# A change to a kernel

A Trainium2 kernel in raw Bass. Each change is traced through the code before it is run; then its result is given, and at the end why.

## The inputs

From the reference program:

~~~python
D_MODEL = 2048
BATCH = 1
SEQ = 512
DEPTH = 1
CHUNK = 64
N_MEM = 256
EPS = 1e-6
DSA_HEADS = 8
DSA_HEAD_DIM = 128
DSA_LATENT = 256
IDX_HEADS = 8
IDX_DIM = 64
TOPK_MAX = 256
Q_BLOCK = 128
ML_HEADS = 4
ML_QK_DIM = 128
ML_V_DIM = 256
CONV_W = 4
D_MIX = DSA_HEADS * DSA_HEAD_DIM + ML_HEADS * ML_V_DIM
IN_SIZES = (
    DSA_HEADS * DSA_HEAD_DIM,
    DSA_LATENT,
    IDX_HEADS * IDX_DIM,
    IDX_DIM,
    IDX_HEADS,
    ML_HEADS * ML_QK_DIM,
    ML_HEADS * ML_QK_DIM,
    ML_HEADS * ML_V_DIM,
    ML_HEADS,
    ML_HEADS,
    ML_HEADS * ML_V_DIM,
)
D_IN = sum(IN_SIZES)
X_HEADS = 4
X_HEAD_DIM = D_MODEL // X_HEADS
N_GROUPS = 4
EXP_PER_GROUP = 8
N_EXPERTS = N_GROUPS * EXP_PER_GROUP
TOPK_IN_GROUP = 2
D_EXPERT = 512
MOE_BLOCK = 128
kernel_name = "hybrid_dsa_mlstm_hiermoe_layer"
~~~

The reference program's inputs, by name, type and shape:

~~~text
x: float32 [1, 512, 2048]
mem: float32 [1, 256, 2048]
norm_mix_g: float32 [1, 2048]
w_in: float32 [1, 2048, 4944]
kv_norm_g: float32 [1, 256]
k_idx_norm_g: float32 [1, 64]
w_uk: float32 [1, 256, 8, 128]
w_uv: float32 [1, 256, 8, 128]
conv_w: float32 [1, 4, 1024]
conv_b: float32 [1, 1024]
gate_b: float32 [1, 8]
ml_norm_g: float32 [1, 1024]
w_out: float32 [1, 2048, 2048]
norm_x_g: float32 [1, 2048]
mem_norm_g: float32 [1, 2048]
w_cq: float32 [1, 2048, 2048]
w_ckv: float32 [1, 2048, 4096]
w_co: float32 [1, 2048, 2048]
norm_ffn_g: float32 [1, 2048]
w_group: float32 [1, 2048, 4]
b_group: float32 [1, 4]
w_router: float32 [1, 2048, 32]
b_router: float32 [1, 32]
w_gate: float32 [1, 32, 2048, 512]
w_up: float32 [1, 32, 2048, 512]
w_down: float32 [1, 32, 512, 2048]
final_norm_g: float32 [2048]
~~~

## The kernel

This version passes the check below. Parts that the changes do not touch are left out, as marked.

~~~python
from contextlib import ExitStack
import numpy as np
import concourse.bass as bass
from concourse import mybir
F32 = mybir.dt.float32
F32R = mybir.dt.float32r
I32 = mybir.dt.int32
U32 = mybir.dt.uint32
ALU = mybir.AluOpType
ACT = mybir.ActivationFunctionType
AX = mybir.AxisListType
P = 128
EPS = 1e-6
T, D = 512, 2048
TT = T // P
# ... lines 16 to 26 left out
G, EG = 4, 8
NE = G * EG
F = 512
FT = F // P
BLOCK = 64
MAX_MORE = (2 * T - 1) // BLOCK
NB = NE + MAX_MORE
# ... lines 34 to 40 left out
def layer(nc, x, mem, norm_mix_g, w_in, kv_norm_g, k_idx_norm_g, w_uk, w_uv, conv_w, conv_b, gate_b,
          ml_norm_g, w_out, norm_x_g, mem_norm_g, w_cq, w_ckv, w_co, norm_ffn_g, w_group, b_group,
          w_router, b_router, w_gate, w_up, w_down, final_norm_g, out):
    with ExitStack() as ctx:
        def at(name, shape, off_kb, dt=F32):
            return nc.alloc_sbuf_tensor_at(name, shape, dt, offset=BASE + int(off_kb * KB))
        def sem(name):
            return ctx.enter_context(nc.semaphore(name))
# ... lines 49 to 83 left out
        x_res = at("x_res", [P, TT, D], 136)
# ... lines 85 to 109 left out
        r_log_t = at("r_log_t", [64, T], 172)
        fin_gain = at("fin_gain", [P, D], 174)
        y_back = [at(f"y_back{t}", [P, 2, D], 16 * t) for t in range(TT)]
# ... lines 113 to 121 left out
        ident = small("ident", [P, P])
# ... lines 123 to 140 left out
        psd = [ctx.enter_context(nc.psum_tensor(f"psd{m}", [P, 512], F32)) for m in range(4)]
        psx = [ctx.enter_context(nc.psum_tensor(f"psx{m}", [P, 512], F32)) for m in range(4)]
        low[0] = 198.0
        before = small("before", [P, P])
# ... lines 145 to 154 left out
        iota_b = small("iota_b", [1, MAX_MORE])
        r_bias = small("r_bias", [P, G + NE])
        more_i = small("more_i", [1, MAX_MORE + 1], I32)
        g_log8 = small("g_log8", [P, TT, 8])
        assert low[0] <= 204.0, low
        low[0] = 128.0
        r_log = small("r_log", [P, TT, G + NE])
# ... lines 162 to 164 left out
        g_oh = small("g_oh", [P, TT, G])
        g_exp = small("g_exp", [P, TT, G])
        g_sum = small("g_sum", [P, TT])
        e_mul = small("e_mul", [P, TT, G, EG])
# ... lines 169 to 186 left out
        more_end = small("more_end", [P, NE])
# ... lines 188 to 195 left out
        more_f = small("more_f", [1, MAX_MORE + 1])
        more_cmp = small("more_cmp", [1, MAX_MORE, NE])
# ... lines 198 to 215 left out
        dve_own = sem("dve_own")
# ... lines 217 to 231 left out
            "pt_done", "pt_out", "pv_done", "ol_out_a", "ol_out_d", "o_done", "o_hi", "o_lo"))
        g_turned, g_abs, g_ln, g_sumd, g_em, g_pick, g_tok, g_tok_out = (sem(s) for s in (
            "g_turned", "g_abs", "g_ln", "g_sumd", "g_em", "g_pick", "g_tok", "g_tok_out"))
        c_turned, c_out, conv_done, silu_done = (sem(s) for s in (
            "c_turned", "c_out", "conv_done", "silu_done"))
        m_row, m_exp, m_sel, m_qk, m_p, m_pv, m_den, m_hs, m_sq, m_norm, m_turned, m_hi, m_lo = (
            sem("m_" + s) for s in ("row", "exp", "sel", "qk", "p", "pv", "den", "hs", "sq", "norm",
                                    "turned", "hi", "lo"))
        xl_done, xl_max, x_exp, x_prob, xt_done, xt_out, xo_done, xo_hi, xo_lo = (
            sem(s) for s in ("xl_done", "xl_max", "x_exp", "x_prob", "xt_done", "xt_out", "xo_done",
                             "xo_hi", "xo_lo"))
        r_land, r_done, r_out, r_back, r_chose, r_neg, r_exp, r_rank, r_row, none_land, slot_store, slot_land = (
            sem(s) for s in ("r_land", "r_done", "r_out", "r_back", "r_chose", "r_neg", "r_exp", "r_rank",
                             "r_row", "none_land", "slot_store", "slot_land"))
        more_done, route_consts = sem("more_done"), sem("route_consts")
        e_land = [sem(f"e_land{r}") for r in range(6)]
        e_hi_done, e_lo_done, e_used = sem("e_hi_done"), sem("e_lo_done"), sem("e_used")
        xg_zero, xg_land, xg_turned, xt_high, xg_out = (sem(s) for s in (
            "xg_zero", "xg_land", "xg_turned", "xt_high", "xg_out"))
        he_silu, he_done, he_turned, he_split_a, he_split_d, y_out_a, y_out_d, y_store = (sem(s) for s in (
            "he_silu", "he_done", "he_turned", "he_split_a", "he_split_d", "y_out_a", "y_out_d", "y_store"))
# ... lines 253 to 259 stand in the diff
        SEGS = [("misc", 1, MISC), ("head_t", 5, 512), ("head_n", 4, 512), ("out", 4, 512),
                ("cq", 4, 512), ("k", 4, 512), ("v", 4, 512), ("co", 4, 512)]
        first = {}
        blocks = 0
        for name, n, _ in SEGS:
            first[name] = blocks
            blocks += n
        SEG_N = {name: n for name, n, _ in SEGS}
        SEG_W = {name: w for name, _, w in SEGS}
        NEXT = {a[0]: b[0] for a, b in zip(SEGS, SEGS[1:])}
        w_in_v = w_in[0].rearrange("(k p) n -> p k n", p=P)
        ckv_v = w_ckv[0].rearrange("(k p) n -> p k n", p=P)
        SEG_SRC = {
            "misc": (w_in_v, 0), "head_t": (w_in_v, MISC), "head_n": (w_in_v, MISC + 5 * 512),
            "out": (w_out[0].rearrange("(k p) n -> p k n", p=P), 0),
            "cq": (w_cq[0].rearrange("(k p) n -> p k n", p=P), 0),
            "k": (ckv_v, 0), "v": (ckv_v, D),
            "co": (w_co[0].rearrange("(k p) n -> p k n", p=P), 0),
        }
        NORM_AT = {"mix": 0, "x": 4, "mem": 8, "ffn": 10}
        SQ_AT = {"out": 1, "x": 1, "co": 1 + 4 * TT, "ffn": 1 + 4 * TT}
        NORM_N = {"mix": 4, "x": 4, "mem": 2, "ffn": 4}
# ... lines 282 to 288 left out
        def _(sp):
# ... lines 290 to 335 left out
            sp.dma_start(x_res[:, :, :], x[0].rearrange("(t p) d -> p t d", p=P)).then_inc(res_land, 16)
# ... lines 337 to 349 left out
            sp.dma_start(w_r[:, :, 0:G], w_group[0].rearrange("(k p) g -> p k g", p=P)).then_inc(r_land, 16)
            sp.dma_start(w_r[:, :, G:G + NE], w_router[0].rearrange("(k p) g -> p k g", p=P)).then_inc(r_land, 16)
            sp.dma_start(r_bias[:, 0:G], b_group[0:1, :].to_broadcast([P, G])).then_inc(r_land, 16)
            sp.dma_start(r_bias[:, G:G + NE], b_router[0:1, :].to_broadcast([P, NE])).then_inc(r_land, 16)
# ... lines 354 to 358 left out
                one_e = slice(e, e + 1) if isinstance(e, int) else bass.ds(e, 1)
                if r < 8:
                    w, q = (w_gate, w_up)[r // 4][0], r % 4
                    src = w[one_e].rearrange("e (p k) f -> p (e k) f", k=KT)[:, 4 * q:4 * q + 4, :]
                    dst = e_raw[r % 6][:, :].rearrange("p (k f) -> p k f", k=4)
                else:
                    src = w_down[0][one_e].rearrange("e f d -> (e f) d")[P * (r - 8):P * (r - 7), :]
                    dst = e_raw[r % 6][:, :]
                sp.dma_start(dst, src).then_inc(e_land[r % 6], 16)
            def expert(b, e):
                for r in range(12):
                    sp.wait_ge(e_lo_done, b * 12 + (r - 5))
                    expert_piece(e, r)
            def store_rows(t):
                sp.wait_ge(n_xs, NORM_AT["ffn"] + t + 1)
                sp.dma_start(h_rows[t * P:(t + 1) * P, :], ffn_xs[t % 2][:, :]).then_inc(h_store[t % 2], 16)
            for r in range(6):
                expert_piece(0, r)
                if r < TT:
                    store_rows(r)
            for r in range(6, 9):
                sp.wait_ge(e_lo_done, r - 5)
# ... lines 381 to 386 stand in the diff
                expert_piece(0, r)
            with sp.Fori(1, NE) as e:
                expert(e, e)
            sp.wait_ge(more_done, 1)
            n_more = sp.value_load(more_i[0:1, MAX_MORE:MAX_MORE + 1], min_val=0, max_val=MAX_MORE)
            with sp.If(n_more > 0):
                with sp.Fori(0, MAX_MORE) as b:
                    with sp.If(n_more > b):
                        expert(b + NE, sp.value_load(more_i[0:1, bass.ds(b, 1)], min_val=0, max_val=NE - 1))
            sp.wait_ge(experts_done, 1)
            for t in range(TT):
                sp.dma_start(y_back[t][:, :, :],
                             y_rows.rearrange("(k t p) d -> t p k d", k=2, p=P)[t]).then_inc(back_land[t], 16)
            for t in range(TT):
                sp.wait_ge(f_out, t + 1)
                sp.dma_start(out[0, t * P:(t + 1) * P, :], fin_o[t % 2][:, :]).then_inc(f_store[t % 2], 16)
            for r in range(2):
                sp.wait_ge(f_store[r], 16 * TT // 2)
        @block.gpsimd
        def _(pool):
            pool.memset(ident[:, :], 0.0).then_inc(pool_own, 1)
            pool.memset(ones_col[:, :], 1.0).then_inc(consts, 1)
            pool.wait_ge(pool_own, 1)
            pool.affine_select(out=ident[:, :], in_=ident[:, :], compare_op=ALU.not_equal, fill=1.0, base=0,
# ... lines 411 to 415 left out
            for n in range(4 * ML_H):
                pool.wait_ge(m_exp, n + 1)
                w = w_exp[n % 2][:, 0:P]
                pool.affine_select(out=w, in_=w, compare_op=ALU.is_ge, fill=0.0, base=0,
# ... lines 420 to 424 left out
            pool.memset(w_r[:, :, G + NE:64], 0.0).then_inc(pool_own, 1)
# ... lines 426 to 432 left out
            pool.iota(iota_b[:, :], [[1, MAX_MORE]], base=0, channel_multiplier=0,
# ... lines 434 to 438 left out
            pool.memset(g_log8[:, :, :], NEG).then_inc(pool_own, 1)
# ... lines 440 to 469 left out
                pool.wait_ge(put_copied, b + 1)
                wait_alone(pool, y_out_a, b * 2 + 2, slot_land, 16)
                pool.wait_ge(y_out_d, b * 2 + 2)
                pool.indirect_dma_start(
                    out=y_rows[:, :], out_offset=bass.IndirectOffsetOnAxis(ap=put_idx[:, 1:2], axis=0),
                    in_=y_sb[:, :], in_offset=None,
                    bounds_check=2 * T - 1, oob_is_err=False).then_inc(y_store, 16)
            pool.wait_ge(xg_zero, 1)
            take(0)
            take(1)
            put(0)
            with pool.Fori(1, NE - 1) as b:
                take(b + 1)
                put(b)
            put(NE - 1)
            pool.wait_ge(more_done, 1)
            n_more = pool.value_load(more_i[0:1, MAX_MORE:MAX_MORE + 1], min_val=0, max_val=MAX_MORE)
            with pool.If(n_more > 0):
                with pool.Fori(0, MAX_MORE) as b:
                    with pool.If(n_more > b):
                        take(b + NE)
# ... lines 491 to 496 stand in the diff
                base, n, w = first[name], SEG_N[name], SEG_W[name]
                hi, lo = (mem_hi, mem_lo) if name in ("k", "v") else (act_hi, act_lo)
                def one(i):
                    b = base + i
                    for j in range(8):
                        pe.wait_ge(lo_done, b * 8 + (j + 1))
                        for m in range(4):
                            for kk in range(2):
                                kt = 2 * j + kk
                                if kt == 0 and not (isinstance(b, int) and b == 0):
                                    pe.wait_ge(bank_free[m], b)
                                wh, wl = w_hi[j % 2][:, kk, :], w_lo[j % 2][:, kk, :]
                                if mode == "features":
                                    o = psd[m][:, 0:n_tok]
                                    c = slice(P * m, P * m + P)
                                    pairs = [(wh[:, c], hi[:, kt, 0:n_tok]), (wh[:, c], lo[:, kt, 0:n_tok]),
                                             (wl[:, c], hi[:, kt, 0:n_tok])]
                                elif mode == "tokens":
                                    o = psd[m][:, 0:w]
                                    c = slice(P * m, P * m + P)
                                    pairs = [(hi[:, kt, c], wh[:, 0:w]), (hi[:, kt, c], wl[:, 0:w]),
                                             (lo[:, kt, c], wh[:, 0:w])]
                                else:
                                    o = psd[m][:, 0:256]
# ... lines 521 to 535 left out
            def turn_norm(name, src, tiles=None):
                for t in tiles or range(NORM_N[name]):
                    pe.wait_ge(n_xs, NORM_AT[name] + t + 1)
                    for g in range(4):
# ... lines 540 to 542 left out
                        for k in range(4):
                            kt = 4 * g + k
                            ins = pe.transpose(psx[g][:, P * k:P * k + P], src[t % 2][:, kt * P:kt * P + P], ident[:, :])
# ... lines 546 to 552 left out
            for c in range(CT):
                for t in range(TT):
                    ins = pe.transpose(psx[c][:, P * t:P * t + P], c_kv[:, t, P * c:P * c + P], ident[:, :])
                ins.then_inc(k_turned, 1)
            for t in range(TT):
                ins = pe.transpose(psx[2][:, P * t:P * t + P], k_idx_n[:, t, :], ident[:, :])
# ... lines 559 to 561 left out
            pe.transpose(psx[3][:, 0:nr], conv_rows[:, :], ident[0:nr, 0:nr]).then_inc(c_turned, 1)
            for b in range(4):
# ... lines 564 to 569 left out
                for h in range(2):
                    for c in range(CT):
                        d0 = (2 * b + h) * DSA_D
                        ins = pe.transpose(psx[b][:, DSA_C * h + P * c:DSA_C * h + P * c + P],
                                           w_uk_raw[:, c, d0:d0 + DSA_D], ident[:, :])
# ... lines 575 to 587 left out
            for g in range(2):
                for t in range(TT):
                    ins = pe.transpose(psx[g][0:ML_H, P * t:P * t + P],
                                       misc[:, t, MISC - 8 + 4 * g:MISC - 4 + 4 * g], ident[:, :])
# ... lines 592 to 595 left out
            for t in range(TT):
                pe.transpose(psx[2][:, 4 * t:4 * t + 4], rows[4][:, P * t:P * t + P], ident[0:ML_H, 0:ML_H])
                ins = pe.transpose(psx[2][:, 16 + 4 * t:20 + 4 * t], rows[6][:, P * t:P * t + P], ident[0:ML_H, 0:ML_H])
# ... lines 599 to 624 left out
            def turn(i, h):
# ... lines 626 to 631 left out
                for k in range(i + 1):
                    ins = pe.transpose(psd[2 + h % 2][:, P * k:P * k + P], prob[n % 3][:, P * k:P * k + P], ident[:, :])
                ins.then_inc(pt_done, 1)
            def values(i, g):
# ... lines 636 to 639 left out
                for c in range(CT):
                    for k in range(i + 1):
                        ins = pe.matmul(psd[c][:, :], c_kv[:, k, P * c:P * c + P],
# ... lines 643 to 645 left out
            def outputs(i):
# ... lines 647 to 650 left out
                for g in range(2):
                    for h in range(4):
                        for c in range(CT):
                            hh = 4 * g + h
                            ins = pe.matmul(psd[2 + g][:, P * h:P * h + P], w_uv_s[:, c, DSA_D * hh:DSA_D * hh + DSA_D],
# ... lines 656 to 673 left out
            for h in range(ML_H):
# ... lines 675 to 688 left out
                for i in range(TT):
                    o = psd[i // 2][:, 256 * (i % 2):256 * (i % 2) + 256]
# ... lines 691 to 693 left out
                    for j in range(i + 1):
                        ins = pe.matmul(psd[2 + h % 2][:, i:i + 1], p_ml[:, j, P * i:P * i + P], ones_col[:, :],
# ... lines 696 to 699 left out
            for f in range(8):
                if f >= 4:
                    pe.wait_ge(m_lo, f - 3)
                for t in range(TT):
                    ins = pe.transpose(psx[f % 4][:, P * t:P * t + P], hs[:, t, P * f:P * f + P], ident[:, :])
# ... lines 705 to 724 left out
            def x_turn(n):
# ... lines 726 to 728 left out
                for m in range(MT):
                    ins = pe.transpose(psx[3][:, P * m:P * m + P], xp[n % 3][:, P * m:P * m + P], ident[:, :])
                ins.then_inc(xt_done, 1)
            def x_values(h):
                pe.wait_ge(xt_out, TT * h + TT)
                for d in range(4):
                    if h:
                        pe.wait_ge(xo_lo, 4 * (h - 1) + d + 1)
                    for m in range(MT):
                        c = X_D * h + P * d
                        ins = pe.matmul(psd[d][:, :], x_v[:, m, c:c + P], xp_t[:, h % 2, m, :],
# ... lines 740 to 742 left out
            x_logits(1)
            for n in range(X_H * TT):
                if n + 2 < X_H * TT:
                    x_logits(n + 2)
                x_turn(n)
                if n and n % TT == 0:
                    x_values(n // TT - 1)
            x_values(X_H - 1)
            pe.wait_ge(xo_lo, 16)
            dense("co", "tokens")
            def route(t):
                pe.wait_ge(n_lo, 4 * (NORM_AT["ffn"] + t + 1))
                for kt in range(KT):
                    ins = pe.matmul(psd[t][0:64, 0:P], w_r[:, kt, :], h_t[:, kt, P * t:P * t + P],
                                    start=(kt == 0), stop=(kt == KT - 1))
                ins.then_inc(r_done, 1)
            turn_norm("ffn", ffn_xs, (0, 1))
            pe.wait_ge(r_land, 4 * 16)
            pe.wait_ge(route_consts, 2)
            for t in range(TT):
                route(t)
                if t + 2 < TT:
# ... lines 765 to 771 stand in the diff
                    ins = pe.matmul(psx[0][:, NE * t:NE * t + NE], before[:, :] if s == t else ones_sq[:, :],
                                    chose[:, s, :], start=(s == 0), stop=(s == t))
            for s in range(TT):
                ins = pe.matmul(psx[1][:, 0:NE], ones_sq[:, :], chose[:, s, :], start=(s == 0), stop=(s == TT - 1))
            ins.then_inc(r_rank, 1)
            def turn_rows(b):
                wait_alone(pe, xg_land, b * 16 + 16, consts, 2)
                for k in range(KT):
                    ins = pe.transpose(psx[2 + k // 8][:, BLOCK * (k % 8):BLOCK * (k % 8) + BLOCK],
                                       xg[:, k:D:KT], ident[0:BLOCK, 0:BLOCK])
                ins.then_inc(xg_turned, 1)
            def passes(o, x_hi, x_lo, w_hi_, w_lo_, start, stop):
                pe.matmul(o, x_hi, w_hi_, start=start, stop=False)
                pe.matmul(o, x_hi, w_lo_, start=False, stop=False)
                return pe.matmul(o, x_lo, w_hi_, start=False, stop=stop)
            def gate_up(b):
                pe.wait_ge(xg_out, b * 2 + 2)
                for r in range(8):
                    u, q = r // 4, r % 4
                    pe.wait_ge(e_lo_done, b * 12 + (r + 1))
                    for k in range(4):
                        c = slice(512 * k, 512 * k + 512)
# ... lines 794 to 796 left out
            def down(b):
                wait_alone(pe, he_done, b + 1, consts, 2)
                for f in range(FT):
                    ins = pe.transpose(psx[0][:, BLOCK * f:BLOCK * f + BLOCK], he[:, P * f:P * f + P], ident[0:BLOCK, 0:BLOCK])
# ... lines 801 to 806 left out
                for f in range(FT):
                    r = 8 + f
                    pe.wait_ge(e_lo_done, b * 12 + (r + 1))
                    for m in range(4):
                        c = slice(512 * m, 512 * m + 512)
                        ins = passes(psd[m][0:BLOCK, :], he_hi[:, f, :], he_lo[:, f, :], e_hi[r % 3][:, c],
# ... lines 813 to 824 left out
            pe.wait_ge(more_done, 1)
            n_more = pe.value_load(more_i[0:1, MAX_MORE:MAX_MORE + 1], min_val=0, max_val=MAX_MORE)
            with pe.If(n_more > 0):
                with pe.Fori(0, MAX_MORE) as b:
# ... lines 829 to 833 left out
        def _(act):
# ... lines 835 to 887 left out
            def part_squares(name):
                def go(i):
                    for m in range(TT):
# ... lines 891 to 894 left out
                        act.activation(sq_part_junk[:, :], x_res[:, m, c], ACT.Square, accum_out=part).then_inc(q_sq, 1)
# ... lines 896 to 910 left out
            dense("misc", lambda i, m: act.activation(misc[:, m, :], psd[m][:, 0:MISC], ACT.Copy))
# ... lines 912 to 922 left out
            dense("head_t", lambda i, m: act.activation(proj_t[:, bass.ds(i * 4 + m, 1) if not isinstance(i, int) else
                                                               slice(4 * i + m, 4 * i + m + 1), :], psd[m][:, :], ACT.Copy))
# ... lines 925 to 939 left out
            def head_n_out(i, m):
                return act.activation(proj_n[:, m, 512 * i:512 * i + 512], psd[m][:, :], ACT.Copy if i < 2 else ACT.Sigmoid)
# ... lines 942 to 968 left out
            def turned(i, h):
# ... lines 970 to 973 left out
                act.activation(prob_t[:, 0:i + 1, h % 4, :],
                               psd[2 + h % 2][:, 0:P * (i + 1)].rearrange("p (k q) -> p k q", k=i + 1),
                               ACT.Copy).then_inc(pt_out, 1)
            def latent_out(i, g):
# ... lines 978 to 980 left out
                act.activation(o_lat[:, 0, 4 * g:4 * g + 4, :], psd[0][:, :].rearrange("p (h q) -> p h q", h=4),
                               ACT.Copy).then_inc(ol_out_a, 1)
            q_out(0)
            for i in range(TT):
# ... lines 985 to 995 left out
                for g in range(2):
                    act.wait_ge(o_done, 2 * i + g + 1)
                    act.activation(act_hi[:, 4 * g:4 * g + 4, P * i:P * i + P],
                                   psd[2 + g][:, :].rearrange("p (h q) -> p h q", h=4), ACT.Copy).then_inc(o_hi, 1)
# ... lines 1000 to 1010 left out
            for h in range(ML_H):
# ... lines 1012 to 1014 left out
                for i in range(TT):
                    act.activation(hs[:, i, ML_V * h:ML_V * h + ML_V], psd[i // 2][:, 256 * (i % 2):256 * (i % 2) + 256],
# ... lines 1017 to 1036 left out
            dense("cq", lambda i, m: act.activation(x_q[:, slice(4 * i + m, 4 * i + m + 1) if isinstance(i, int) else
                                                        bass.ds(i * 4 + m, 1), :], psd[m][:, :], ACT.Copy),
# ... lines 1039 to 1041 left out
            dense("k", lambda i, m: act.activation(x_k[:, slice(4 * i + m, 4 * i + m + 1) if isinstance(i, int) else
                                                       bass.ds(i * 4 + m, 1), :], psd[m][:, 0:N_MEM], ACT.Copy))
            def v_out(i, m):
                c = 256 * (m % 2)
                c = slice(512 * i + c, 512 * i + c + 256) if isinstance(i, int) else bass.ds(i * 512 + c, 256)
                return act.activation(x_v[:, m // 2, c], psd[m][:, 0:256], ACT.Copy)
            dense("v", v_out)
            def x_soft(n):
# ... lines 1050 to 1052 left out
                act.activation(xp[n % 3][:, :], psx[n % 3][:, 0:N_MEM], ACT.Exp, scale=float(X_D) ** -0.5,
# ... lines 1054 to 1061 left out
            def x_out(h):
                for d in range(4):
                    k = 4 * h + d
                    act.wait_ge(xo_done, k + 1)
                    act.activation(act_hi[:, k, :], psd[d][:, :], ACT.Copy).then_inc(xo_hi, 1)
# ... lines 1067 to 1088 left out
            for t in range(TT):
                act.wait_ge(r_done, t + 1)
                act.activation(r_log_t[:, P * t:P * t + P], psd[t][0:64, 0:P], ACT.Copy).then_inc(r_out, 1)
            for t in range(TT):
                act.wait_ge(r_neg, 1)
                act.activation(g_exp[:, t, :], r_log[:, t, 0:G], ACT.Exp, bias=neg_m[:, 0, t:t + 1],
# ... lines 1095 to 1105 left out
            def expert(b, ahead):
# ... lines 1107 to 1114 left out
                               ACT.Copy).then_inc(he_split_a, 1)
                e_split(b, 10)
                if ahead:
                    rows_out(b + 1)
                for r in range(11, 15 if ahead else 12):
                    e_split(b, r)
                act.wait_ge(put_copied, b + 1)
                act.wait_ge(e_used, b * 12 + 12)
                for m in (0, 2):
                    act.activation(y_sb[:, 512 * m:512 * m + 512], psd[m][0:BLOCK, :], ACT.Copy,
                                   scale=put_idx[:, 2:3].bitcast(F32)).then_inc(y_out_a, 1)
            rows_out(0)
            with act.Fori(0, NE - 1) as b:
                expert(b, True)
            expert(NE - 1, False)
            act.wait_ge(more_done, 1)
            n_more = act.value_load(more_i[0:1, MAX_MORE:MAX_MORE + 1], min_val=0, max_val=MAX_MORE)
            with act.If(n_more > 0):
                with act.Fori(0, MAX_MORE) as b:
                    with act.If(n_more > b):
                        for r in range(3):
                            e_split(b + NE, r)
# ... lines 1137 to 1143 stand in the diff
                root(t, 1)
        @block.vector
        def _(dve):
            own = [0]
            def link(ins):
                own[0] += 1
                ins.then_inc(dve_own, 1)
                dve.wait_ge(dve_own, own[0])
            def split(name, i, j):
                b = first[name] + i
                w = SEG_W[name] if j < 8 else SEG_W[NEXT[name]] if SEG_N[name] == 1 or isinstance(i, int) else SEG_W[name]
                dve.wait_ge(hi_done, b * 8 + (j + 1))
                dve.tensor_tensor(w_lo[j % 2][:, :, 0:w], w_raw[j % 4][:, :, 0:w], w_hi[j % 2][:, :, 0:w].bitcast(F32),
                                  ALU.subtract).then_inc(lo_done, 1)
            def dense(name, evac, banks=lambda i: (1, 3), beside=None, before_last=None):
                base, n = first[name], SEG_N[name]
                def one(i, top):
                    for j in range(2, min(top, 9)):
                        split(name, i, j)
                        if beside is not None:
                            beside(i, j - 2)
                    for m in banks(i):
# ... lines 1166 to 1184 left out
            def rstd(c0, n, inv):
                roots[0] += 1
                var, r, t = stats[:, 1, c0:c0 + n], stats[:, 2, c0:c0 + n], stats[:, 3, c0:c0 + n]
                dve.tensor_scalar(var, stats[:, 0, c0:c0 + n], inv, EPS, ALU.mult, ALU.add).then_inc(n_var, 1)
# ... lines 1189 to 1192 left out
                link(dve.tensor_scalar(t, t, -0.5, 1.5, ALU.mult, ALU.add))
# ... lines 1194 to 1212 left out
            def norm(name, dst, g, lo, n_gain):
                base = NORM_AT[name]
                dve.wait_ge(q_sq, SQ_AT[name] + 4 * TT)
                link(dve.tensor_reduce(stats[:, 0, 0:TT], sq_part[:, :, :], AX.X, ALU.add))
                rstd(0, TT, 1.0 / D)
                dve.wait_ge(gain_land, 16 * n_gain)
                scale(x_res[:, 0, :], dst, g, 0)
                for t in range(TT):
                    if t + 1 < TT:
# ... lines 1222 to 1225 left out
                        scale(x_res[:, t + 1, :], dst, g, t + 1)
# ... lines 1227 to 1241 left out
            dense("misc", lambda i, m: dve.tensor_copy(misc[:, m, :], psd[m][:, 0:MISC]))
            dve.wait_ge(k_sq, 8)
            rstd(0, 8, 1.0 / DSA_C)
            dve.tensor_scalar(idx_w[:, :, :], misc[:, :, DSA_C + IDX_D:DSA_C + IDX_D + IDX_H],
                              float(IDX_H * IDX_D) ** -0.5, None, ALU.mult).then_inc(consts, 1)
# ... lines 1247 to 1254 left out
            dense("head_t", lambda i, m: dve.tensor_copy(proj_t[:, one_of(i, m), :], psd[m][:, :]))
# ... lines 1256 to 1261 left out
            for n in range(3 * IDX_H):
# ... lines 1263 to 1268 left out
                else:
                    dve.wait_ge(score_done, n)
                    dve.scalar_tensor_tensor(chosen[i][:, :], relu_dot[n % 2][:, 0:s], idx_w[:, i, h:h + 1],
                                             chosen[i][:, :], ALU.mult, ALU.add).then_inc(score_done, 1)
# ... lines 1273 to 1285 left out
            def gates_in():
                dve.wait_ge(g_turned, 2)
                dve.wait_ge(const_land, 5 * 16)
                link(dve.tensor_scalar(rows[0][:, :], psx[0][0:ML_H, :], gate_i[:, :], None, ALU.add))
                link(dve.tensor_scalar(rows[1][:, :], psx[1][0:ML_H, :], gate_f[:, :], None, ALU.add))
# ... lines 1291 to 1293 left out
            def gates_summed():
                dve.wait_ge(g_ln, 1)
                link(dve.scalar_tensor_tensor(rows[1][:, :], rows[1][:, :], 0.0, rows[2][:, :], ALU.min, ALU.subtract))
                link(dve.tensor_tensor_scan(rows[3][:, :], r_ones[:, :], rows[1][:, :], 0.0, ALU.mult, ALU.add))
                link(dve.tensor_tensor(rows[4][:, :], rows[0][:, :], rows[3][:, :], ALU.subtract))
                link(dve.tensor_tensor_scan(rows[5][:, :], r_ones[:, :], rows[4][:, :], 0.0, ALU.mult, ALU.max))
                dve.tensor_tensor(rows[6][:, :], rows[3][:, :], rows[5][:, :], ALU.add).then_inc(g_sumd, 1)
            def convolved(f):
# ... lines 1302 to 1305 left out
                link(dve.tensor_scalar(dst, src, tap(3), tap(4), ALU.mult, ALU.add))
                for j in (2, 1):
                    s = 3 - j
                    link(dve.scalar_tensor_tensor(dst[:, s:T], src[:, 0:T - s], tap(j), dst[:, s:T], ALU.mult, ALU.add))
                dve.scalar_tensor_tensor(dst[:, 3:T], src[:, 0:T - 3], tap(0), dst[:, 3:T], ALU.mult,
                                         ALU.add).then_inc(conv_done, 1)
# ... lines 1312 to 1319 left out
            dense("head_n", lambda i, m: dve.tensor_copy(proj_n[:, m, 512 * i:512 * i + 512], psd[m][:, :]),
# ... lines 1321 to 1335 left out
            def masked(i, h):
# ... lines 1337 to 1341 left out
                dve.tensor_tensor_reduce(out=prob[n % 3][:, 0:s], in0=psx[h % 4][:, 0:s],
                                         in1=bias0[:, :] if i == 0 else chosen[i][:, :], scale=float(DSA_D) ** -0.5,
                                         scalar=-3.0e38, op0=ALU.add, op1=ALU.max,
# ... lines 1345 to 1354 left out
            def latent_out(i, g):
# ... lines 1356 to 1358 left out
                dve.tensor_copy(o_lat[:, 1, 4 * g:4 * g + 4, :],
                                psd[1][:, :].rearrange("p (h q) -> p h q", h=4)).then_inc(ol_out_d, 1)
            q_out(0)
            for i in range(TT):
# ... lines 1363 to 1373 left out
                for g in range(2):
                    dve.wait_ge(o_hi, 2 * i + g + 1)
                    a = (slice(None), slice(4 * g, 4 * g + 4), slice(P * i, P * i + P))
                    dve.tensor_tensor(act_lo[a], psd[2 + g][:, :].rearrange("p (h q) -> p h q", h=4),
                                      act_hi[a].bitcast(F32), ALU.subtract).then_inc(o_lo, 1)
            dve.tensor_copy(pick_row[:, :, :], ident[0:ML_H, 0:ML_H].unsqueeze(2).to_broadcast([ML_H, ML_H, P])).then_inc(g_pick, 1)
            dve.wait_ge(g_tok_out, 2)
            def weigh(h):
                for j in range(TT):
# ... lines 1383 to 1387 left out
                    dve.scalar_tensor_tensor(p_ml[:, j, P * j:T], psx[2 + n % 2][:, 0:T - P * j], float(ML_K) ** -0.5,
                                             w_exp[n % 2][:, 0:T - P * j], ALU.mult, ALU.mult).then_inc(m_p, 1)
            for h in range(ML_H):
                weigh(h)
                dve.wait_ge(m_pv, 4 * h + 4)
                den = psd[2 + h % 2][:, 0:TT]
# ... lines 1394 to 1409 left out
            def add_res(i, m):
                c = slice(512 * i, 512 * i + 512) if isinstance(i, int) else bass.ds(i * 512, 512)
                return dve.tensor_tensor(x_res[:, m, c], psd[m][:, :], x_res[:, m, c], ALU.add)
# ... lines 1413 to 1422 left out
            dense("cq", lambda i, m: dve.tensor_copy(x_q[:, one_of(i, m), :], psd[m][:, :]), before_last=mem_normed)
            for t in range(MT):
                turned_tile("mem", t, (mem_hi, mem_lo))
            dense("k", lambda i, m: dve.tensor_copy(x_k[:, one_of(i, m), :], psd[m][:, 0:N_MEM]))
            def v_out(i, m):
                c = 256 * (m % 2)
                c = slice(512 * i + c, 512 * i + c + 256) if isinstance(i, int) else bass.ds(i * 512 + c, 256)
                return dve.tensor_copy(x_v[:, m // 2, c], psd[m][:, 0:256])
            dense("v", v_out)
            def x_max(n):
                dve.wait_ge(xl_done, n + 1)
                link(dve.tensor_reduce(head_max[:, n:n + 1], psx[n % 3][:, 0:N_MEM], AX.X, ALU.max))
                dve.tensor_scalar(head_neg[:, n:n + 1], head_max[:, n:n + 1], -float(X_D) ** -0.5, None,
                                  ALU.mult).then_inc(xl_max, 1)
            def x_out(h):
                for d in range(4):
                    k = 4 * h + d
                    dve.wait_ge(xo_hi, k + 1)
                    dve.tensor_tensor(act_lo[:, k, :], psd[d][:, :], act_hi[:, k, :].bitcast(F32),
                                      ALU.subtract).then_inc(xo_lo, 1)
            x_max(0)
            x_max(1)
            for n in range(X_H * TT):
                dve.wait_ge(x_exp, n + 1)
                link(dve.reciprocal(head_inv[:, n:n + 1], head_sum[:, n:n + 1]))
                dve.tensor_scalar(xp[n % 3][:, :], xp[n % 3][:, :], head_inv[:, n:n + 1], None,
                                  ALU.mult).then_inc(x_prob, 1)
                if n + 2 < X_H * TT:
                    x_max(n + 2)
                if n > TT and n % TT == 1:
                    x_out(n // TT - 1)
            x_out(X_H - 1)
            dense("co", add_res, banks=lambda i: (0, 1, 2, 3))
            norm("ffn", ffn_xs, gain, None, 4)
            def spread(ap, shape, axis):
                return ap.unsqueeze(axis).to_broadcast(shape)
            def e_split(b, r):
                dve.wait_ge(e_hi_done, b * 12 + (r + 1))
                dve.tensor_tensor(e_lo[r % 3][:, :], e_raw[r % 6][:, :], e_hi[r % 3][:, :].bitcast(F32),
# ... lines 1462 to 1471 stand in the diff
            link(dve.tensor_copy(g_sel[:, :], g_idx[:, :, 0]))
            link(dve.tensor_tensor(g_oh[:, :, :], spread(iota_e[:, 0:G], [P, TT, G], 1),
                                   spread(g_sel[:, :], [P, TT, G], 2), ALU.is_equal))
            for t in range(TT):
                link(dve.tensor_tensor(e_mul[:, t, :, :], r_log[:, t, G:G + NE].rearrange("p (g e) -> p g e", g=G),
                                       spread(g_oh[:, t, :], [P, G, EG], 2), ALU.mult))
            link(dve.tensor_reduce(e_log[:, :, :], e_mul[:, :, :, :].rearrange("p t g e -> p t e g"), AX.X, ALU.add))
            for t in range(TT):
                link(dve.max(e_top[:, t, :], e_log[:, t, :]))
            dve.tensor_scalar(neg_m[:, 1, :], e_top[:, :, 0], -1.0, None, ALU.mult).then_inc(r_neg, 1)
            dve.wait_ge(r_exp, 8)
            for t in range(TT):
                link(dve.max(e_best[:, t, :], e_exp[:, t, :]))
                link(dve.max_index(e_idx[:, t, :], e_best[:, t, :], e_exp[:, t, :]))
            link(dve.tensor_copy(e_id[:, :, :], e_idx[:, :, 0:2]))
            link(dve.scalar_tensor_tensor(e_id[:, :, :], spread(g_sel[:, :], [P, TT, 2], 2), float(EG), e_id[:, :, :],
                                          ALU.mult, ALU.add))
            link(dve.tensor_tensor(e_den[:, :], e_best[:, :, 0], e_best[:, :, 1], ALU.add))
            link(dve.tensor_tensor(e_den[:, :], e_den[:, :], g_sum[:, :], ALU.mult))
            link(dve.reciprocal(e_den[:, :], e_den[:, :]))
            link(dve.tensor_tensor(gate[:, :, :], e_best[:, :, 0:2], spread(e_den[:, :], [P, TT, 2], 2), ALU.mult))
            for t in range(TT):
                link(dve.tensor_tensor(one_hot[:, t, :, :], spread(iota_e[:, :], [P, 2, NE], 1),
                                       spread(e_id[:, t, :], [P, 2, NE], 2), ALU.is_equal))
            dve.tensor_tensor(chose[:, :, :], one_hot[:, :, 0, :], one_hot[:, :, 1, :], ALU.add).then_inc(r_chose, 1)
            for r in range(3):
                e_split(0, r)
            dve.wait_ge(r_rank, 1)
            link(dve.tensor_copy(rank[:, :, :], psx[0][:, 0:TT * NE].rearrange("p (t e) -> p t e", t=TT)))
            link(dve.tensor_copy(count[:, :], psx[1][:, 0:NE]))
            link(dve.tensor_tensor(full[:, :, :], spread(count[:, :], [P, NE, 8], 2), spread(iota_m[:, :], [P, NE, 8], 1),
                                   ALU.is_gt))
# ... lines 1504 to 1515 stand in the diff
                    link(dve.tensor_tensor(picked[:, t, :, :], one_hot[:, t, :, :], s, ALU.mult))
                link(dve.tensor_reduce(dst[:, :, :], picked[:, :, :, :], AX.X, ALU.add))
            for t in range(TT):
                link(dve.tensor_tensor(pos_full[:, t, :, :], spread(pos[:, t, :], [P, 2, 8], 2),
                                       spread(iota_m[:, :], [P, 2, 8], 1), ALU.is_ge))
            link(dve.tensor_reduce(pos_q[:, :, :], pos_full[:, :, :, :], AX.X, ALU.add))
            link(dve.tensor_tensor(row_f[:, :, :], pos_at[:, :, :], pos_q[:, :, :], ALU.add))
            link(dve.tensor_scalar(row_f[:, :, :], row_f[:, :, :], float(NE - 1), None, ALU.add))
            link(dve.tensor_tensor(row_f[:, :, :], row_f[:, :, :], e_id[:, :, :], ALU.subtract))
            link(dve.tensor_scalar(row_t[:, :, :], pos_q[:, :, :], 0.0, None, ALU.is_gt))
            link(dve.tensor_tensor(row_f[:, :, :], row_f[:, :, :], row_t[:, :, :], ALU.mult))
            link(dve.tensor_tensor(row_f[:, :, :], row_f[:, :, :], e_id[:, :, :], ALU.add))
            link(dve.tensor_tensor(row_f[:, :, :], row_f[:, :, :], pos_q[:, :, :], ALU.subtract))
            link(dve.scalar_tensor_tensor(row_f[:, :, :], row_f[:, :, :], float(BLOCK), pos[:, :, :], ALU.mult, ALU.add))
# ... lines 1530 to 1535 stand in the diff
                    dve.tensor_tensor(xt_lo[:, 8 * k:8 * k + 8, :], psx[2 + k][:, :].rearrange("p (k s) -> p k s", k=8),
                                      xt_hi[:, 8 * k:8 * k + 8, :].bitcast(F32), ALU.subtract).then_inc(xg_out, 1)
            def expert(b, ahead):
                for r in range(3, 10):
                    e_split(b, r)
                dve.wait_ge(he_silu, b + 1)
                dve.wait_ge(e_used, b * 12 + 8)
                dve.tensor_tensor(he[:, :], psx[1][0:BLOCK, :], he_g[:, :], ALU.mult).then_inc(he_done, 1)
                dve.wait_ge(he_split_a, b + 1)
                dve.tensor_tensor(he_lo[:, :, :], psx[0][:, 0:FT * BLOCK].rearrange("p (f s) -> p f s", f=FT),
                                  he_hi[:, :, :].bitcast(F32), ALU.subtract).then_inc(he_split_d, 1)
                e_split(b, 10)
                if ahead:
                    rows_out(b + 1)
                for r in range(11, 15 if ahead else 12):
                    e_split(b, r)
                dve.wait_ge(put_copied, b + 1)
                dve.wait_ge(e_used, b * 12 + 12)
                for m in (1, 3):
                    dve.tensor_scalar(y_sb[:, 512 * m:512 * m + 512], psd[m][0:BLOCK, :], put_idx[:, 2:3].bitcast(F32),
                                      None, ALU.mult).then_inc(y_out_d, 1)
            rows_out(0)
            with dve.Fori(0, NE - 1) as b:
                expert(b, True)
            expert(NE - 1, False)
            n_more = dve.value_load(more_i[0:1, MAX_MORE:MAX_MORE + 1], min_val=0, max_val=MAX_MORE)
            with dve.If(n_more > 0):
                with dve.Fori(0, MAX_MORE) as b:
                    with dve.If(n_more > b):
                        for r in range(3):
                            e_split(b + NE, r)
                        rows_out(b + NE)
                        expert(b + NE, False)
            dve.wait_ge(fg_land, 16)
            def finish(t):
                dve.wait_ge(f_sq, t + 1)
                rstd(t, 1, 1.0 / D)
                if t >= 2:
                    dve.wait_ge(f_store[t % 2], 16 * (t // 2))
# ... lines 1575 to 1584 stand in the diff
_INS = ["x", "mem", "norm_mix_g", "w_in", "kv_norm_g", "k_idx_norm_g", "w_uk", "w_uv", "conv_w", "conv_b", "gate_b",
        "ml_norm_g", "w_out", "norm_x_g", "mem_norm_g", "w_cq", "w_ckv", "w_co", "norm_ffn_g", "w_group", "b_group",
        "w_router", "b_router", "w_gate", "w_up", "w_down", "final_norm_g"]
_OUTS = [((1, T, D), "float32")]
def _w_in_columns(w):
    sizes = [DSA_H * DSA_D, DSA_C, IDX_H * IDX_D, IDX_D, IDX_H, ML_H * ML_K, ML_H * ML_K, ML_H * ML_V, ML_H, ML_H,
             ML_H * ML_V]
    dq, ckv, qi, ki, wi, mq, mk, mv, mi, mf, mo = np.split(np.asarray(w), np.cumsum(sizes)[:-1], axis=-1)
    return np.concatenate([ckv, ki, wi, mi, mf, dq, qi, mq, mk, mv, mo], axis=-1)
def kernel(**inputs):
    import concourse.bacc as _bacc
    from concourse import mybir as _mybir
    from concourse.bass_utils import run_bass_kernel_spmd as _run
    nc = _bacc.Bacc("TRN2", target_bir_lowering=False, num_devices=1)
    arrays, args = {}, []
    for name in _INS:
        a = _w_in_columns(inputs[name]) if name == "w_in" else inputs[name]
        a = np.ascontiguousarray(a)
        arrays[f"in_{name}_dram"] = a
        args.append(nc.dram_tensor(f"in_{name}_dram", a.shape, _mybir.dt.from_np(a.dtype), kind="ExternalInput").ap())
    for i, (shape, dtype) in enumerate(_OUTS):
        dt = _mybir.dt.from_np(np.dtype(dtype))
# ... lines 1607 to 1610 left out
~~~

## The check

Each version is built for the chip and then run in the instruction-level simulator with its race detector on. The run must end, and the outputs must be finite and agree with the reference within bounds. A version can fail by a data race, a semaphore race, a deadlock, NaN or inf, wrong values, a read of memory that it has not written, or a refusal by the build. The simulator fills memory that was never written with NaN and refuses most reads of bytes that still belong to an earlier tile.

## Change 1, to the kernel above

~~~diff
--- before.py
+++ after.py
@@ -253,7 +253,7 @@
         take_copied, put_copied, put_used, experts_done = (sem(s) for s in (
             "take_copied", "put_copied", "put_used", "experts_done"))
         back_land = [sem(f"back_land{t}") for t in range(TT)]
-        f_add, f_sq, f_out = (sem(s) for s in ("f_add", "f_sq", "f_out"))
+        f_pair, f_add, f_sq, f_out = (sem(s) for s in ("f_pair", "f_add", "f_sq", "f_out"))
         h_store = [sem(f"h_store{r}") for r in range(2)]
         f_store = [sem(f"f_store{r}") for r in range(2)]
         fg_land = sem("fg_land")
@@ -381,6 +381,7 @@
                 expert_piece(0, r)
             sp.wait_ge(slot_store, 16 * 2 * TT)
             sp.dma_start(slots[:, :, :], slot_rows.rearrange("(b s) c -> s b c", s=BLOCK)).then_inc(slot_land, 16)
+            sp.wait_ge(more_done, 1)
             sp.dma_start(fin_gain[:, :], final_norm_g.rearrange("(a d) -> a d", a=1).to_broadcast([P, D])).then_inc(fg_land, 16)
             for r in range(9, 12):
                 sp.wait_ge(e_lo_done, r - 5)
@@ -491,6 +492,9 @@
                         put(b + NE)
             pool.wait_ge(y_store, n_more * 16 + 16 * NE)
             pool.sem_inc(experts_done, 1)
+            for t in range(1, TT):
+                pool.wait_ge(back_land[t], 16)
+                pool.tensor_tensor(y_back[t][:, 0, :], y_back[t][:, 0, :], y_back[t][:, 1, :], ALU.add).then_inc(f_pair, 1)
         @block.tensor
         def _(pe):
             def dense(name, mode, n_tok=512):
@@ -765,7 +769,8 @@
                     turn_norm("ffn", ffn_xs, (t + 2,))
             for t in range(TT):
                 pe.wait_ge(r_out, t + 1)
-                pe.transpose(psd[t][:, 256:320], r_log_t[:, P * t:P * t + P], ident[0:64, 0:64]).then_inc(r_back, 1)
+                ins = pe.transpose(psx[0][:, 64 * t:64 * t + 64], r_log_t[:, P * t:P * t + P], ident[0:64, 0:64])
+            ins.then_inc(r_back, 1)
             pe.wait_ge(r_chose, 1)
             for t in range(TT):
                 for s in range(t + 1):
@@ -1137,7 +1142,7 @@
                         rows_out(b + NE)
                         expert(b + NE, False)
             for t in range(TT):
-                act.wait_ge(f_add, 2 * t + 2)
+                act.wait_ge(f_add, t + 1)
                 if t:
                     act.wait_ge(f_sq, t)
                 act.activation(xs_f[:, :], x_res[:, t, :], ACT.Square, accum_out=stats[:, 0, t:t + 1]).then_inc(f_sq, 1)
@@ -1462,10 +1467,11 @@
                                   ALU.subtract).then_inc(e_lo_done, 1)
             dve.wait_ge(r_land, 64)
             dve.wait_ge(route_consts, 2)
-            for t in range(TT):
-                dve.wait_ge(r_back, t + 1)
-                link(dve.tensor_tensor(r_log[:, t, :], psd[t][:, 256:256 + G + NE], r_bias[:, :], ALU.add))
-                link(dve.tensor_copy(g_log8[:, t, 0:G], r_log[:, t, 0:G]))
+            dve.wait_ge(r_back, 1)
+            link(dve.tensor_tensor(r_log[:, :, :], psx[0][:, 0:64 * TT].rearrange("p (t r) -> p t r", t=TT)[:, :, 0:G + NE],
+                                   spread(r_bias[:, :], [P, TT, G + NE], 1), ALU.add))
+            link(dve.tensor_copy(g_log8[:, :, 0:G], r_log[:, :, 0:G]))
+            for t in range(TT):
                 link(dve.max(g_top[:, t, :], g_log8[:, t, :]))
                 link(dve.max_index(g_idx[:, t, :], g_top[:, t, :], g_log8[:, t, :]))
             dve.tensor_scalar(neg_m[:, 0, :], g_top[:, :, 0], -1.0, None, ALU.mult).then_inc(r_neg, 1)
@@ -1504,12 +1510,6 @@
             link(dve.tensor_reduce(more[:, :], full[:, :, :], AX.X, ALU.add))
             link(dve.tensor_tensor_scan(more_end[:, :], ones32[:, :], more[:, :], 0.0, ALU.mult, ALU.add))
             link(dve.tensor_tensor(more_at[:, :], more_end[:, :], more[:, :], ALU.subtract))
-            link(dve.tensor_tensor(more_cmp[:, :, :], spread(iota_b[:, :], [1, MAX_MORE, NE], 2),
-                                   spread(more_end[0:1, :], [1, MAX_MORE, NE], 1), ALU.is_ge))
-            link(dve.tensor_reduce(more_f[:, 0:MAX_MORE], more_cmp[:, :, :], AX.X, ALU.add))
-            link(dve.tensor_scalar(more_f[:, 0:MAX_MORE], more_f[:, 0:MAX_MORE], float(NE - 1), None, ALU.min))
-            link(dve.tensor_copy(more_f[:, MAX_MORE:MAX_MORE + 1], more_end[0:1, NE - 1:NE]))
-            dve.tensor_copy(more_i[:, :], more_f[:, :]).then_inc(more_done, 1)
             for src, dst in ((rank, pos), (more_at, pos_at)):
                 for t in range(TT):
                     s = spread(src[:, t, :] if src is rank else src[:, :], [P, 2, NE], 1)
@@ -1530,6 +1530,12 @@
             link(dve.tensor_copy(slot_new[:, :, :, 0:2], tok_f[:, :, :, :]))
             link(dve.tensor_copy(slot_new[:, :, :, 2].bitcast(F32), gate[:, :, :]))
             dve.tensor_copy(row_i[:, :, :], row_f[:, :, :]).then_inc(r_row, 1)
+            link(dve.tensor_tensor(more_cmp[:, :, :], spread(iota_b[:, :], [1, MAX_MORE, NE], 2),
+                                   spread(more_end[0:1, :], [1, MAX_MORE, NE], 1), ALU.is_ge))
+            link(dve.tensor_reduce(more_f[:, 0:MAX_MORE], more_cmp[:, :, :], AX.X, ALU.add))
+            link(dve.tensor_scalar(more_f[:, 0:MAX_MORE], more_f[:, 0:MAX_MORE], float(NE - 1), None, ALU.min))
+            link(dve.tensor_copy(more_f[:, MAX_MORE:MAX_MORE + 1], more_end[0:1, NE - 1:NE]))
+            dve.tensor_copy(more_i[:, :], more_f[:, :]).then_inc(more_done, 1)
             def rows_out(b):
                 for k in range(2):
                     dve.wait_ge(xt_high, b * 2 + (k + 1))
@@ -1575,10 +1581,12 @@
                 dve.scalar_tensor_tensor(fin_o[t % 2][:, :], x_res[:, t, :], stats[:, 2, t:t + 1], fin_gain[:, :],
                                          ALU.mult, ALU.mult).then_inc(f_out, 1)
             for t in range(TT):
-                dve.wait_ge(back_land[t], 16)
-                for k in range(2):
-                    dve.tensor_tensor(x_res[:, t, :], x_res[:, t, :], y_back[t][:, k, :], ALU.add).then_inc(f_add, 1)
-                    dve.wait_ge(f_add, 2 * t + k + 1)
+                if t == 0:
+                    dve.wait_ge(back_land[t], 16)
+                    link(dve.tensor_tensor(y_back[t][:, 0, :], y_back[t][:, 0, :], y_back[t][:, 1, :], ALU.add))
+                else:
+                    dve.wait_ge(f_pair, t)
+                dve.tensor_tensor(x_res[:, t, :], x_res[:, t, :], y_back[t][:, 0, :], ALU.add).then_inc(f_add, 1)
                 if t:
                     finish(t - 1)
             finish(TT - 1)
~~~

### Trace

**Step 1. The hunks.**
- H1: a new semaphore `f_pair`.
- H2: SP waits `more_done >= 1` before the `fin_gain` DMA (174 to 182 KB).
- H3: Pool adds the halves of `y_back[t]` for t = 1..3 and increments `f_pair`.
- H4: router transposes move from `psd[t][:, 256:320]` to `psx[0][:, 64*t:64*t+64]`, with one `r_back` increment instead of four.
- H5: ScalarE waits `f_add >= t + 1` instead of `2 * t + 2`.
- H6: DVE waits `r_back >= 1` once, then one add and one copy cover all four tiles (`r_log`, `g_log8`).
- H7, H8: the `more_cmp` / `more_f` / `more_i` chain moves from after `more_at` to after `r_row`.
- H9: the final residual takes a presummed pair; `f_add` rises once per t.

**Step 2. H4, is `psx[0]` free?** `turn_norm("ffn")` last filled it. PE then ran `route(3)`, which waits `n_lo >= 4 * (10 + 3 + 1) = 56`. That is every quarter of every ffn tile, 14 tiles times 4. The increment lines are left out, but `n_lo` is the same signal on which `route` reads `h_t`, so it likely stands behind the PSUM reads that fill `h_t`. The transposes are issued after this wait.

Shapes: the input is [64,128], the identity is [64,64] and the output is [128,64] fp32. For t = 0 the columns are 0..63, for t = 3 they are 192..255, all inside the 512-column bank. Each transpose reads `r_log_t` after `r_out >= t + 1`.

Could one increment on the last transpose be too weak? The Trainium skill's TensorE page says MATMULs start and complete in program order, and a transpose is a MATMUL, so the fourth's completion covers the first three.

**Step 3. H4, the next user of the bank.** The rank matmuls write `psx[0][:, NE*t:...]` from column 0 on. They follow `pe.wait_ge(r_chose, 1)`. DVE raises `r_chose` long after `link(dve.tensor_tensor(r_log...))`, whose link waits for its completion. The PSUM read is finished before PE writes again. ScalarE meanwhile reads `psd[t]` at `r_out`, another bank. No collision arises here. A later transpose also cannot clear anything still needed, since nothing accumulates across them.

**Step 4. H6, operands and counts.** `r_back` reaches 1 once and is waited for at 1; printed lines show no other waiter. The input `psx[0][:, 0:256]` becomes [128,4,64], cut to [128,4,36]. `spread(r_bias, [P,4,36], 1)` gives [P,1,36] broadcast to [P,4,36]. The output `r_log` is [P,4,36]. There is one PSUM input and one SBUF input, legal for VectorE. `spread` is defined before `e_split`, ahead of its use.

The 64-row transposed block holds G + NE = 36 useful columns, and 0:36 is what is read. The weight rows beyond 36 were zeroed by `pool.memset(w_r[:, :, G + NE:64], 0.0)`.

The copy writes `g_log8[:, :, 0:4]`. Columns 4..7 hold Pool's NEG, behind `route_consts >= 2` as before. The copy and add are both linked, so `dve.max` reads landed data. `neg_m` reads `g_top` after the linked loop.

**Step 5. H7/H8, waiters on `more_done`.** SP, Pool, PE and ScalarE each wait before `value_load`. DVE does not: is its read of `more_i` behind its own copy? The copy increments `more_done` and has no link, and the old linked instructions that followed it are gone. What orders it now? SP waits `more_done` before `fin_gain`, then issues pieces 9 to 11. ScalarE splits piece 9 only after it lands, raising `e_hi_done`; DVE's `e_split(0, 9)` waits `e_hi_done >= 10`. DVE therefore reaches its `value_load` behind a chain that starts at the copy's completion. That closes it.

Inputs of the moved chain: `more_end` was linked, and `iota_b` is Pool's, written early and used before in the same way. The printed lines between do not write `more_end`, `more_cmp` or `more_f`. Each of the first four moved instructions is linked, so the copy reads a complete `more_f` of 16 entries (MAX_MORE = 1023 // 64 = 15, plus the count).

**Step 6. H2, memory and deadlock.** If `fin_gain` covers router scratch, the added wait puts its write after the last of the moved reads. The slots load and `xg` gather are not held by `more_done`; whether their bytes meet `more_*` lies in left-out declarations.

Can SP's wait hang? DVE needs, before `more_done`, `e_hi_done` up to 3 and `r_rank`. Pieces 0 to 8 were issued before this wait; pieces 6 to 8 need `e_lo_done` 1 to 3, which come from `e_split(0, 0..2)`, ahead of `r_rank`. `slot_store` needs `r_row`, which precedes the moved chain. The chain needs nothing from SP. No cycle.

**Step 7. H3, the Pool adds.** Pool first waits for all `y_store` increments, raises `experts_done`, then waits `back_land[t] >= 16`. SP issues those loads on `experts_done`, needing no `f_pair`. One DMA per `back_land[t]` makes 16 the full count. Both operands and the output are fp32 SBUF of [128,2048], which is legal on GpSimd; PSUM is not involved. `y_back[1]` is 16..32 KB, `y_back[3]` is 48..64 KB, disjoint tiles. In-place use is element for element, and each add touches a different tile, so the warning about Q7 cores reading each other's partitions does not apply. `f_pair` reaches 1, 2, 3 after t = 1, 2, 3.

**Step 8. H9 and H5, trips.**
- t = 0: DVE waits `back_land[0]`, the linked pair add completes, then the `x_res` add raises `f_add` to 1. ScalarE at t = 0 waits for 1.
- t = 1: DVE waits `f_pair >= 1`, adds, `f_add` becomes 2. `finish(0)` waits `f_sq >= 1`, which ScalarE raised after `f_add >= 1`, so the unlinked write of `x_res[:, 0, :]` is complete before DVE reads it.
- t = 3: `f_pair >= 3`, `f_add` becomes 4, `finish(2)`, then `finish(3)` on `f_sq >= 4`.

The removed `dve.wait_ge(f_add, ...)` guarded two dependent adds into one `x_res` tile; only one remains. Could `fin_o` or `xs_f` meet a `y_back` tile that Pool still uses? Their addresses are left out, but `finish(0)` already ran before tiles 2 and 3 were consumed. The sum x + (y0 + y1) differs from (x + y0) + y1 only in rounding. `own` counts stay in step, since the new link is in an unrolled loop.

**Step 9. Weighing.** No fault follows from the printed lines. The riskiest new accesses are the reuse of `psx[0]`, closed by `pe.wait_ge(n_lo, 4 * (NORM_AT["ffn"] + t + 1))` and `pe.wait_ge(r_chose, 1)`, and the later router scratch, covered against `fin_gain` by `sp.wait_ge(more_done, 1)`. What remains open is hidden overlap of `more_*` with gather buffers. The expectation is a pass.

Verdict before the run: it passes the check (chance of passing: 87 in 100).

### Result

The version passed the check.

## Why change 1 passed

A near version failed with a data race:

~~~text
RaceCondition: Single-core race (core 0)
WRITE(fin_gain_140) without proper synchronization with prior op READ(more_end_207) which is DVE instruction #1014, but this WRITE is only synchronized with DVE instructions through #1013. The current op is SDMA packets on HWDGE queue of SP (qSPDynamicHW) engines 0,1,2,3,4,5,6,7,8,9,10,11,12,13,14,15 (#278 on engine 0).
Prior Instruction I-9453 : DVE TensorTensor out=[dt.float32@more_cmp_217_set:[[480, 1], [1, 480]]] in=[dt.float32@iota_b_179_set:[[15, 1], [1, 15], [0, 32]], dt.float32@more_end_207_set:[[32, 1], [0, 15], [1, 32]]] op=AluOpType.is_ge  update:S[dve_own]++1
[cut]
~~~

From that version to this one:

~~~diff
--- before.py
+++ after.py
@@ -382,4 +382,5 @@
             sp.wait_ge(slot_store, 16 * 2 * TT)
             sp.dma_start(slots[:, :, :], slot_rows.rearrange("(b s) c -> s b c", s=BLOCK)).then_inc(slot_land, 16)
+            sp.wait_ge(more_done, 1)
             sp.dma_start(fin_gain[:, :], final_norm_g.rearrange("(a d) -> a d", a=1).to_broadcast([P, D])).then_inc(fg_land, 16)
             for r in range(9, 12):
~~~

The riskiest spot is `fin_gain`, whose bytes overlap router scratch, as the message shows for `more_end_207`. Change 1 moves the `more_cmp`, `more_f` and `more_i` chain behind the `row_i` copy that raises `r_row`. In the earlier passing kernel the chain stood before that copy, and its first four steps were linked. SP's `sp.wait_ge(slot_store, 16 * 2 * TT)`, which by its names rests on `r_row` (the Pool lines are left out, so likely), therefore covered the reads.

After the move that wait stops at `row_i`. The near version lacks `sp.wait_ge(more_done, 1)`. Its message says the `fin_gain_140` write is synchronized with DVE through #1013, while the `is_ge` read of `more_end_207` is #1014. The printed order makes #1013 likely the `row_i` copy.

`more_done` is raised by the last instruction of the chain, and each of the four before it is passed to `link`, which waits for its completion. The added wait thus puts all the moved reads before the DMA. It cannot hang: pieces 0 to 8 are issued before it, and of the expert pieces the instructions up to the chain's end need only `e_hi_done` up to 3, from pieces 0 to 2. The rule comes from the message and code: a DMA over bytes that another engine reads must wait for that engine's last read of them.

The trace in hindsight. Step 6 decided it: it put the `fin_gain` write after the moved reads and showed that SP's wait closes no cycle, with pieces 6 to 8 needing `e_lo_done` 1 to 3. It left the overlap as "If `fin_gain` covers router scratch"; the near version's message settles that for `more_end_207`. Its claim that `slot_store` needs `r_row` rests on left-out Pool lines. Step 2 rests on left-out increments of `n_lo`, and step 5 on ScalarE's left-out split lines. Step 8 argued `fin_o` and `xs_f` placement from issue order, with the addresses left out. The pass settles those doubts for the simulator, including whether `more_*` meets the gather buffers; the chip was not run.

To carry over. When a chain of reads is moved past the instruction whose semaphore released its scratch bytes, find the DMA that reuses those bytes and check that it waits for the chain's new last instruction, and that this wait closes no cycle.
